# A change to a kernel

A Trainium2 kernel in raw Bass. Each change is traced through the code before it is run; then its result is given, and at the end why.

## The inputs

From the reference program:

~~~python
D_MODEL = 2048
BATCH = 1
SEQ = 256
DEPTH = 1
CHUNK = 64
D_HGRN = D_MODEL // 2
HGRN_HEAD_DIM = 128
HGRN_HEADS = D_HGRN // HGRN_HEAD_DIM
D_POOL = D_MODEL - D_HGRN
POOL_WINDOWS = (2, 4, 8, 16)
N_POOL_GROUPS = len(POOL_WINDOWS)
POOL_GROUP_DIM = D_POOL // N_POOL_GROUPS
D_IN = 4 * D_HGRN + D_POOL
D_FF = 5632
RMS_EPS = 1e-6
kernel_name = "hymba_style_hgrn2_pool_macaron_block"
_drawn_inputs = setup_inputs
def setup_inputs(seed: int = 0) -> dict:
    key = jax.random.key(seed)
    ks = jax.random.split(key, 20)
    n = jax.random.normal
    def gain(k, d):
        return 1.0 + 0.02 * n(k, (DEPTH, d), jnp.float32)
    return {
        "x": n(ks[0], (BATCH, SEQ, D_MODEL), jnp.float32),
        "ffn1_pre_g": gain(ks[1], D_MODEL),
        "ffn1_w_gate": n(ks[2], (DEPTH, D_MODEL, D_FF), jnp.float32) * D_MODEL ** -0.5,
        "ffn1_w_up": n(ks[3], (DEPTH, D_MODEL, D_FF), jnp.float32) * D_MODEL ** -0.5,
        "ffn1_w_down": n(ks[4], (DEPTH, D_FF, D_MODEL), jnp.float32) * D_FF ** -0.5,
        "ffn1_post_g": gain(ks[5], D_MODEL),
        "mix_pre_g": gain(ks[6], D_MODEL),
        "w_in": n(ks[7], (DEPTH, D_MODEL, D_IN), jnp.float32) * D_MODEL ** -0.5,
        "hgrn_lb_logits": n(ks[8], (DEPTH + 1, D_HGRN), jnp.float32),
        "hgrn_g_norm": gain(ks[9], HGRN_HEAD_DIM),
        "w_pool": n(ks[10], (DEPTH, N_POOL_GROUPS, POOL_GROUP_DIM, POOL_GROUP_DIM), jnp.float32) * POOL_GROUP_DIM ** -0.5,
        "pool_scale": gain(ks[11], D_POOL),
        "w_out": n(ks[12], (DEPTH, D_MODEL, D_MODEL), jnp.float32) * D_MODEL ** -0.5,
        "mix_post_g": gain(ks[13], D_MODEL),
        "ffn2_pre_g": gain(ks[14], D_MODEL),
        "ffn2_w_gate": n(ks[15], (DEPTH, D_MODEL, D_FF), jnp.float32) * D_MODEL ** -0.5,
        "ffn2_w_up": n(ks[16], (DEPTH, D_MODEL, D_FF), jnp.float32) * D_MODEL ** -0.5,
        "ffn2_w_down": n(ks[17], (DEPTH, D_FF, D_MODEL), jnp.float32) * D_FF ** -0.5,
        "ffn2_post_g": gain(ks[18], D_MODEL),
    }
def setup_inputs(seed=0):
    import zlib
    import numpy as np
    out = dict(_drawn_inputs(seed))
    spreads = {}
    factors = {'ffn1_pre_g': 3.28,
     'ffn1_post_g': 4.731,
     'hgrn_g_norm': 24.148,
     'pool_scale': 18.369,
     'mix_post_g': 10.977,
     'ffn2_pre_g': 18.521,
     'ffn2_post_g': 35.168}
    for name, (base, spread) in spreads.items():
        noise = np.random.default_rng([zlib.crc32(name.encode()), seed]).standard_normal(out[name].shape)
        drawn = base * np.exp(spread * noise) if base else spread * noise
        out[name] = __import__('jax').numpy.asarray(drawn.astype(out[name].dtype))
    for name, factor in factors.items():
        out[name] = (out[name] * factor).astype(out[name].dtype)
    return out
~~~

## The kernel

This version passes the check below. Parts that the changes do not touch are left out, as marked.

~~~python
import concourse.bass as bass
from concourse import mybir
from concourse.alu_op_type import AluOpType as ALU
from contextlib import ExitStack
P = 128
SEQ, D, FF = 256, 2048, 5632
TOK = SEQ // P
KC = D // P
FC = FF // P
NT = 512
FTILES = FF // NT
DN = D // NT
# ... lines 13 to 22 left out
UNITS = {1: ((0, 0), (0, 1), (1, 0), (1, 1), (0, 2), (1, 2), (0, 3), (1, 3)),
         2: ((0, 0), (1, 0), (0, 1), (1, 1), (0, 2), (1, 2), (0, 3), (1, 3))}
XCOLS = ((0, 256), (256, 512), (512, 1024), (1024, 1536), (1536, 2048))
PAIRS = (0, 1, 2, 3)
# ... lines 27 to 37 left out
NS = len(PAIRS)
UP = 16 + 2 * PLAIN * (FTILES - 1)
NQ = NS * (FTILES - 1)
# ... lines 41 to 71 left out
def vector_sums(f, j, s):
    return VQ * f + (s + 1 if j == 1 else NS + (NS - 1) * (j - 2) + s)
T2, T4, T3, T1, B22, B11, B21 = range(7)
G_FFN1, G_MIX, G_FFN2, LB0, LB1, PSC = 0, 16, 32, 48, 56, 64
VROWS = 72
VEARLY = G_MIX
TB = (4, 5, 6)
JUNK = 7
def build(nc, x_d, g1pre_d, w1g_d, w1u_d, w1d_d, g1post_d, mixpre_d, win_d, lb_d, gnorm_d,
# ... lines 81 to 102 left out
    xf = at("xf", 88, [P, NS, 2, SEQ])
    Sf = at("Sf", 96, [P, 4, NS, P])
    S_hi = at("S_hi", 136, [P, 3, NS, P], f32r)
    S_lo = at("S_lo", 142, [P, 3, NS, P], f32r)
# ... lines 107 to 118 left out
    vcol = at("vcol", 205, [P, VROWS])
# ... lines 120 to 122 left out
    mhalf = at("mhalf", 206, [P, TOK * HEADS])
    lbt = at("lbt", 206.125, [P, 6, HEADS])
    hss = at("hss", 206.375, [P, TOK, HEADS])
    hms = at("hms", 206.5, [P, TOK, HEADS])
    hrr = at("hrr", 206.625, [P, TOK, HEADS])
    yg = [{tn: at(f"yg{d}{tn[0]}{tn[1]}", kib, [P, NT]) for tn, kib in
           zip(UNITS[1] if d == 0 else UNITS[2],
               (152, 154, 200, 202, 160, 162, 164, 166) if d != 1 else (156, 158, 200, 202, 160, 162, 164, 166))}
          for d in range(3)]
    gpost = at("gpost", 176, [P, D])
    yT_hi = hT_hi
    yT_lo = hT_lo
    vrest = at("vrest", 64, [P, P])
    T = at("T", 64, [P, HEADS, SEQ])
    pooledT = at("pooledT", 64, [P, HEADS, SEQ])
    u_sb = at("u_sb", 72, [P, TOK, DH])
    qP = at("qP", 80, [P, HEADS, SEQ])
    osq = at("osq", 80, [P, TOK, DH])
    kR = at("kR", 88, [P, HEADS, SEQ])
    orn = at("orn", 88, [P, TOK, DH])
    v_sb = at("v_sb", 96, [P, TOK, DH])
    mask = at("mask", 104, [P, len(LEVELS), P])
    wp_sb = at("wp_sb", 108, [P, 8, 256])
    S = at("S", 124, [P, HEADS, 3 * P])
    sg = at("sg", 136, [P, TOK, DH])
    band = at("band", 144, [P, len(WINDOWS), SEQ + P])
    gn_sb = at("gn_sb", 150.5, [P, P])
    with ExitStack() as ctx:
        ps = [ctx.enter_context(nc.psum_tensor(f"ps{i}", [P, NT], f32)) for i in range(8)]
        def sem(name):
            return ctx.enter_context(nc.semaphore(name))
# ... lines 154 to 160 stand in the diff
        d_done, d_p1, d_post = sem("d_done"), sem("d_p1"), sem("d_post")
        h_ev = sem("h_ev")
        hi_ready, lo_ready = sem("hi_ready"), sem("lo_ready")
        w_used = sem("w_used")
        x_in = [sem(f"x_in{i}") for i in range(len(XCOLS))]
        vec_in, vrest_in, gain_in, mixw_in = sem("vec_in"), sem("vrest_in"), sem("gain_in"), sem("mixw_in")
        ident_ok, consts_ok = sem("ident_ok"), sem("consts_ok")
        vcol_tr, vcol_ok = sem("vcol_tr"), sem("vcol_ok")
        silu_ok, h_ok = sem("silu_ok"), sem("h_ok")
        h_tr, h_hi, h_lo = sem("h_tr"), sem("h_hi"), sem("h_lo")
        y_done, y_free, y_sq = sem("y_done"), sem("y_free"), sem("y_sq")
        ms_ok, r_ok = sem("ms_ok"), sem("r_ok")
        xn_ok, x_sq = sem("xn_ok"), sem("x_sq")
        x_tr, x_hi, x_lo = sem("x_tr"), sem("x_hi"), sem("x_lo")
        u_tr, u_hi, u_lo = sem("u_tr"), sem("u_hi"), sem("u_lo")
        dv, gp = sem("dv"), sem("gp")
        nat_ok, in_tr, in_ev, fk_ok = sem("nat_ok"), sem("in_tr"), sem("in_ev"), sem("fk_ok")
        lb_in, lb_exp = sem("lb_in"), sem("lb_exp")
        lev_ready, lev_done, s_last = sem("lev_ready"), sem("lev_done"), sem("s_last")
        o_done, o_sq, hms_ok, hr_ok, orn_ok = (sem(n) for n in ("o_done", "o_sq", "hms_ok", "hr_ok", "orn_ok"))
        pool_mm, pool_ev, wp_mm, yp_hi, yp_lo = (sem(n) for n in ("pool_mm", "pool_ev", "wp_mm", "yp_hi", "yp_lo"))
        yrec_ok, yr_tr, yr_hi, yr_lo = (sem(n) for n in ("yrec_ok", "yr_tr", "yr_hi", "yr_lo"))
        out_ok = sem("out_ok")
        block = ctx.enter_context(nc.Block())
        in_cols = [DH + NT * t for t in range(2)] + [NT * t for t in range(2)] + \
                  [2 * DH + NT * t for t in range(2)] + [4 * DH + NT * t for t in range(2)] + \
                  [3 * DH + NT * t for t in range(2)]
        out_kc = list(range(KC // 2, KC)) + list(range(KC // 2))
        def raw_of(g):
            return raw[:, slot(g), :] if slot(g) < RING else raw2[:, slot(g) - RING, :]
        def hi_of(g):
# ... lines 192 to 197 left out
        def _(sp):
# ... lines 199 to 205 left out
            def up(b, w):
# ... lines 207 to 210 left out
                def half(j, h):
                    i, m = half_of(j, h)
                    load(b + 16 + 2 * PLAIN * (j - 1) + h, part(m, NS + i, j))
                def sums(j, s):
                    q = NS * (j - 1) + s
# ... lines 216 to 301 left out
        def _(pool):
# ... lines 303 to 317 left out
            def group_sums(f):
                for j in range(1, FTILES - 1):
                    q = NS * j
# ... lines 321 to 370 left out
        def _(act):
            def hi(g):
# ... lines 373 to 375 left out
                nc.scalar.activation(hi_of(g), raw_of(g), ACT.Copy).then_inc(hi_ready, 1)
            def half_hi(b, j, h):
                hi(b + 16 + 2 * PLAIN * (j - 1) + h)
            def block_hi(f, j, s):
                q = NS * (j - 1) + s
                a = area(q)
                act.wait_ge(s_in[a], 32 * (NQ // 2 * f + q // 2 + 1))
                nc.scalar.activation(flat(shi[a][:, B22:B21 + 1, :]), flat(sraw[a][:, B22:B21 + 1, :]),
                                     ACT.Copy).then_inc(s_hi, 1)
            def sum_hi(f, j, s):
                q = NS * (j - 1) + s
# ... lines 387 to 390 left out
                    act.wait_ge(s_t, vector_sums(f, j, s))
                nc.scalar.activation(flat(shi[a][:, T2:T1 + 1, :]), flat(sraw[a][:, T2:T1 + 1, :]),
                                     ACT.Copy).then_inc(s_hi, 1)
            squares = {x_sq: 0, y_sq: 0}
            before = []
            def square(dst, src, signal):
                if before:
                    act.wait_ge(*before[-1])
                squares[signal] += 1
                before.append((signal, squares[signal]))
                nc.scalar.activation(ps[JUNK][:], src, ACT.Square, accum_out=dst).then_inc(signal, 1)
            def x_hi_part(step, g0, s):
                act.wait_ge(x_tr, 8 * step + s + 1)
                for c in range(2):
                    k = 2 * s + c
                    ins = nc.scalar.activation(xT_hi[:, k, :], ps[TB[s % 3]][:, c * SEQ:(c + 1) * SEQ],
                                               ACT.Copy, scale=vcol[:, g0 + k:g0 + k + 1])
                ins.then_inc(x_hi, 1)
            def x_square(n):
                for t in range(TOK):
                    square(ss[:, 0, t, n:n + 1], x[:, t, n * NT:(n + 1) * NT], x_sq)
            def unit_square(k, step, u):
                t, n = UNITS[step][u]
                act.wait_ge(xn_ok, 8 * (step - 1) + u + 1)
                square(ss[:, k, t, n:n + 1], x[:, t, n * NT:(n + 1) * NT], x_sq)
            def unit_hi(step, g0, u):
                t, n = UNITS[step][u]
                act.wait_ge(u_tr, 8 * (step - 1) + u + 1)
                act.wait_ge(xn_ok, 8 * (step - 1) + {0: 3 - step, 4: 6, 6: 8}.get(u, u + 1))
                for c in range(4):
                    k = 4 * n + c
# ... lines 422 to 427 stand in the diff
                    nc.scalar.activation(flat(hT[:, 4 * j + 2 * c:4 * j + 2 * c + 2, :]), ps[4 + c][:],
                                         ACT.Copy).then_inc(h_ev, 1)
            def hidden_hi(f, u):
                act.wait_ge(h_ev, 2 * (FTILES * f + u + 1))
                if u in (2, 3, 4):
                    act.wait_ge(dsf_ok, f + 1)
                act.wait_ge(p_done, 7 * NQ * (f + 1))
                act.wait_ge(post_ok, 8 * (FTILES - 1) * (f + 1))
                nc.scalar.activation(flat(hT_hi[:, 4 * u:4 * u + 4, :]), flat(hT[:, 4 * u:4 * u + 4, :]),
                                     ACT.Copy).then_inc(h_hi, 1)
            def down_block_hi(f, i, s):
                act.wait_ge(d_in, 32 * (DP * (2 * f + i) + s + 1))
                nc.scalar.activation(flat(shi[0][:, B22:B21 + 1, :]), flat(sraw[0][:, B22:B21 + 1, :]),
                                     ACT.Copy).then_inc(d_hi, 1)
            def down_sum_hi(f, i, s):
                act.wait_ge(d_t, DP * (2 * f + i) + s + 1)
                nc.scalar.activation(flat(shi[0][:, T2:T1 + 1, :]), flat(sraw[0][:, T2:T1 + 1, :]),
                                     ACT.Copy).then_inc(d_hi, 1)
            def down_first_product(f, i):
                act.wait_ge(d_done, 7 * (DP * (2 * f + i + 1) - 1) + 1)
                nc.scalar.activation(DU[i][0][:], ps[4][:], ACT.Copy).then_inc(d_p1, 1)
            def silu(b, j):
                f, k = (0, 0) if b == U1 else (1, 4)
                act.wait_ge(w_used, b + 16 + 2 * PLAIN * j - 1)
                if j == 0:
                    act.wait_ge(r_ok, 7 if f else 1)
                else:
                    act.wait_ge(h_tr, 2 * (FTILES * f + j))
                for t in range(TOK):
                    nc.scalar.activation(nat[:, t, :], ps[t][:], ACT.Silu,
                                         scale=rr[:, k, t:t + 1]).then_inc(silu_ok, 1)
            def first_tile(b):
                f = 0 if b == U1 else 1
                for h in range(9 if f else 0, 16):
                    hi(b + h)
                    if not f and h == 0:
                        x_hi_part(0, G_FFN1, 1)
                    if not f and h == 2:
                        x_hi_part(0, G_FFN1, 2)
                    if not f and h % 2 == 0 and 2 <= h <= 10:
                        x_hi_part(0, G_FFN1, h // 2 + 2)
                    if not f and h == 12:
                        act.wait_ge(vcol_ok, 2)
                    if not f and h in (12, 13, 14):
# ... lines 472 to 482 stand in the diff
                        x_square(3)
                    if f and h in (9, 11):
                        unit_hi(2, G_FFN2, h // 2 + 2)
                        unit_square(4, 2, h // 2 + 2)
                half_hi(b, 1, 0)
                half_hi(b, 1, 1)
                sum_hi(f, 1, 0)
            def up_tile(b, j):
                f = 0 if b == U1 else 1
                pp = (FTILES - 1) * f + j - 1
                if j == 1:
                    silu(b, 0)
                block_hi(f, j, 1)
                half_hi(b, j, 2)
                sum_hi(f, j, 1)
                half_hi(b, j, 3)
                block_hi(f, j, 2)
                half_hi(b, j, 4)
                sum_hi(f, j, 2)
                half_hi(b, j, 5)
                half_hi(b, j, 6)
                block_hi(f, j, 3)
                sum_hi(f, j, 3)
                half_hi(b, j, 7)
                hi(b + 16 + 2 * PLAIN * j)
                if j < FTILES - 1:
                    block_hi(f, j + 1, 0)
                act.wait_ge(p_done, 7 * (NQ * f + NS * j - 1) + 1)
                act.wait_ge(post_ok, 8 * pp)
                nc.scalar.activation(U[0][:], ps[4][:], ACT.Copy).then_inc(p1_ok, 1)
                hi(b + 16 + 2 * PLAIN * j + 1)
                if j < FTILES - 1:
                    sum_hi(f, j + 1, 0)
                else:
                    hidden_hi(f, 0)
                silu(b, j)
                hidden_out(f, j - 1)
                if j == FTILES - 1:
# ... lines 521 to 549 left out
            def to_mixer(k, b, g0):
                def between(t, n):
                    if (t, n) == (0, 1):
                        hi(b + 2)
                    if (t, n) == (1, 0):
                        unit_hi(1, g0, 0)
                        hi(b + 3)
                pair_last(k, 0, b, between)
                unit_hi(1, g0, 1)
                unit_hi(1, g0, 2)
                unit_hi(1, g0, 3)
                hi(b + 4)
                unit_hi(1, g0, 4)
                unit_square(k + 1, 1, 0)
                unit_square(k + 1, 1, 1)
                unit_hi(1, g0, 5)
                hi(b + 5)
                unit_square(k + 1, 1, 2)
                unit_square(k + 1, 1, 3)
                unit_hi(1, g0, 6)
                hi(b + 6)
                unit_hi(1, g0, 7)
                unit_square(k + 1, 1, 4)
                unit_square(k + 1, 1, 5)
                hi(b + 7)
                unit_square(k + 1, 1, 6)
                unit_square(k + 1, 1, 7)
                hi(b + 8)
            def to_ffn2(k, b, g0):
                def between(t, n):
                    if (t, n) == (0, 1):
                        hi(b + 2)
# ... lines 582 to 594 stand in the diff
                hi(b + 7)
                unit_square(k + 1, 2, 2)
                unit_square(k + 1, 2, 3)
                unit_hi(2, g0, 5)
                hi(b + 8)
                unit_square(k + 1, 2, 4)
                unit_square(k + 1, 2, 5)
            def down(b, d, k):
                f = 0 if b == D1 else 1
                for i in range(2):
                    for n in range(5, DL + 2) if i == 0 else range(3, DL + 1):
                        if i == 0 and n == 6:
                            act.wait_ge(dsf_ok, f + 1)
                            nc.scalar.activation(dS_hi[:].rearrange("p a b c -> p (a b c)"),
                                                 dSf[:].rearrange("p a b c -> p (a b c)"), ACT.Copy).then_inc(dshi_ok, 1)
                            hidden_hi(f, 2)
                        if i == 0 and n == 9:
                            hidden_out(f, FTILES - 1)
                        if n + 1 in DGROUP[i]:
                            down_block_hi(f, i, DGROUP[i].index(n + 1))
                        if n == DGROUP[i][-1] + 2:
                            down_first_product(f, i)
                        hi(b + DL * i + n)
                        if n + 1 in DGROUP[i]:
                            down_sum_hi(f, i, DGROUP[i].index(n + 1))
                        if i == 0 and n in HPLACE:
                            hidden_hi(f, HPLACE[n])
                    if i == 0:
                        pair_middle(k, d, b + DL, b + DL + 2)
            for row, vec in ((G_MIX, mixpre_d), (G_FFN2, g2pre_d), (LB0, lb_d), (PSC, psc_d)):
                rows = vec.rearrange("a (c p) -> (a c) p", p=P)
# ... lines 626 to 633 left out
            for p in range(SPLIT, 8 * INTILES):
# ... lines 635 to 638 left out
                if 1 <= t <= 4 and h == 4:
                    act.wait_ge(in_tr, t)
                    dst, fn = (T, ACT.Sigmoid) if t <= 2 else (qP, ACT.Copy)
# ... lines 642 to 645 left out
                if p == 65:
                    act.wait_ge(lev_done, len(LEVELS) + 2)
                    for c in range(2):
                        nc.scalar.activation(S[:, 4 * c:4 * c + 4, 2 * P:3 * P],
                                             ps[6 + c][:].rearrange("p (h t) -> p h t", h=4),
                                             ACT.Copy).then_inc(s_last, 1)
# ... lines 652 to 656 left out
                if p == 73:
                    act.wait_ge(pool_mm, 1)
                    for c in range(2):
                        nc.scalar.activation(flat(pooledT[:, 2 * c:2 * c + 2, :]), ps[4 + c][:],
                                             ACT.Copy).then_inc(pool_ev, 1)
                if p == 76:
                    act.wait_ge(wp_mm, 1)
                    for c in range(8):
                        ins = nc.scalar.activation(yT_hi[:, 8 + c, :], ps[4 + c // 2][:, SEQ * (c % 2):SEQ * (c % 2 + 1)],
                                                   ACT.Copy, scale=vcol[:, PSC + c:PSC + c + 1])
# ... lines 667 to 669 left out
                if h == 7:
# ... lines 671 to 677 left out
                    for b in range(TOK):
                        nc.scalar.activation(dst[:, b, c0:c0 + NT], ps[2 * (t % 2) + b][:],
                                             ACT.Silu if t >= 8 else ACT.Copy,
                                             scale=rr[:, 2, b:b + 1]).then_inc(nat_ok, 1)
            for i in range(2):
                for h in range(KC):
                    if i == 0 and h in (0, 4):
                        act.wait_ge(yr_tr, h // 4 + 1)
                        for c in range(2):
                            nc.scalar.activation(flat(yT_hi[:, h + 2 * c:h + 2 * c + 2, :]), ps[4 + h // 2 + c][:],
                                                 ACT.Copy).then_inc(yr_hi, 1)
# ... lines 689 to 692 left out
            to_ffn2(3, U2, G_FFN2)
# ... lines 694 to 697 left out
        def _(dve):
# ... lines 699 to 711 left out
            def block_t(f, j, s):
                q = NS * (j - 1) + s
                a = area(q)
                w = sraw[a]
                if s == 0 and j > 1:
                    dve.wait_ge(s_tp, GQ * f + j - 1)
                else:
                    dve.wait_ge(s_in[a], 32 * (NQ // 2 * f + q // 2 + 1))
                    if q >= 2:
                        dve.wait_ge(p_done, 7 * (NQ * f + q - 1))
                    link(V.tensor_tensor(w[:, T3:T1 + 1, :], w[:, T1:T1 + 1, :].broadcast_to([P, 2, NT]),
                                         w[:, B22:B11 + 1, :], ALU.subtract))
                    link(V.tensor_tensor(w[:, T2, :], w[:, B22, :], w[:, T1, :], ALU.subtract))
                    V.tensor_tensor(w[:, T4, :], w[:, B21, :], w[:, T2, :], ALU.subtract).then_inc(s_t, 1)
            def block_sums(f, j, s):
                block_t(f, j, s)
                block_lo(f, j, s)
            def block_lo(f, j, s):
                q = NS * (j - 1) + s
                a = area(q)
                w = sraw[a]
                if s or j == 1:
                    dve.wait_ge(s_t, vector_sums(f, j, s))
                dve.wait_ge(s_hi, 2 * (NQ * f + q) + 1)
                V.tensor_tensor(flat(slo[a][:, B22:B21 + 1, :]), flat(w[:, B22:B21 + 1, :]),
                                flat(shi[a][:, B22:B21 + 1, :]).bitcast(f32), ALU.subtract).then_inc(s_lo, 1)
            def sum_lo(f, j, s):
                q = NS * (j - 1) + s
                a = area(q)
                dve.wait_ge(s_hi, 2 * (NQ * f + q) + 2)
                V.tensor_tensor(flat(slo[a][:, T2:T1 + 1, :]), flat(sraw[a][:, T2:T1 + 1, :]),
                                flat(shi[a][:, T2:T1 + 1, :]).bitcast(f32), ALU.subtract).then_inc(s_lo, 1)
# ... lines 744 to 757 stand in the diff
                    link(V.tensor_tensor(Sf[:, 1], Sf[:, 0], a11, ALU.subtract))
                    V.tensor_tensor(Sf[:, 3], a12, Sf[:, 1], ALU.subtract).then_inc(sf_ok, 1)
            def token_sums_lo(f):
                dve.wait_ge(sfhi_ok, 2 * f + 1)
                V.tensor_tensor(S_lo[:].rearrange("p a b c -> p (a b c)"), Sf[:, 0:3].rearrange("p a b c -> p (a b c)"),
                                S_hi[:].rearrange("p a b c -> p (a b c)").bitcast(f32),
                                ALU.subtract).then_inc(sprep_ok, 1)
            def last_token_sum_lo(f):
                dve.wait_ge(sfhi_ok, 2 * f + 2)
                V.tensor_tensor(xT_lo[:, 0:2 * NS:2, P:2 * P], Sf[:, 3],
                                xT_hi[:, 0:2 * NS:2, P:2 * P].bitcast(f32), ALU.subtract).then_inc(sprep_ok, 1)
            def x_lo_part(step, g0, s):
                dve.wait_ge(x_hi, 8 * step + s + 1)
                for c in range(2):
                    k = 2 * s + c
                    ins = V.scalar_tensor_tensor(out=xT_lo[:, k, :], in0=ps[TB[s % 3]][:, c * SEQ:(c + 1) * SEQ],
                                                 scalar=vcol[:, g0 + k:g0 + k + 1], in1=xT_hi[:, k, :].bitcast(f32),
                                                 op0=ALU.mult, op1=ALU.subtract)
                ins.then_inc(x_lo, 1)
            def unit_lo(step, g0, u):
                t, n = UNITS[step][u]
                dve.wait_ge(u_hi, 8 * (step - 1) + u + 1)
                for c in range(4):
                    k = 4 * n + c
                    ins = V.scalar_tensor_tensor(out=xT_lo[:, k, t * P:(t + 1) * P], in0=ps[TB[u % 3]][:, c * P:(c + 1) * P],
                                                 scalar=vcol[:, g0 + k:g0 + k + 1],
                                                 in1=xT_hi[:, k, t * P:(t + 1) * P].bitcast(f32),
                                                 op0=ALU.mult, op1=ALU.subtract)
                    if c % 2:
                        ins.then_inc(u_lo, 1)
            def mean_square(k, signal, n, t0=0, t1=TOK, over=1.0):
# ... lines 789 to 850 left out
                    dve.wait_ge(silu_ok, 2 * (FTILES * f + j) + t + 1)
                    V.scalar_tensor_tensor(out=nat[:, t, :], in0=ps[2 + t][:], scalar=rr[:, k, t:t + 1],
                                           in1=nat[:, t, :], op0=ALU.mult, op1=ALU.mult).then_inc(h_ok, 1)
            def combine(f, j):
                pp = (FTILES - 1) * f + j - 1
                def add(out, a, b, products, after=None):
                    dve.wait_ge(p_done, 7 * (NQ * f + NS * j - 1) + products)
                    if after is not None:
                        dve.wait_ge(post_ok, 8 * pp + after)
                    V.tensor_tensor(out[:], a[:], b[:], ALU.add).then_inc(post_ok, 1)
                dve.wait_ge(p1_ok, pp + 1)
                add(U[1], ps[6], U[0], 2)
                add(ps[0], ps[0], U[0], 3)
                add(U[2], ps[7], U[1], 4, after=1)
                add(U[3], ps[5], U[1], 5, after=1)
                add(ps[1], ps[1], U[2], 6, after=3)
                add(U[0], ps[5], U[2], 6, after=3)
                add(ps[2], ps[2], U[3], 7, after=4)
                add(ps[3], ps[3], U[0], 7, after=6)
            def first_tile(b):
                f, k = (0, 0) if b == U1 else (1, 4)
                for h in range(9 if f else 0, 16):
                    lo(b + h)
                    if not f and h == 0:
                        x_lo_part(0, G_FFN1, 1)
                    if not f and h == 2:
                        x_lo_part(0, G_FFN1, 2)
                    if not f and h % 2 == 0 and 2 <= h <= 10:
                        x_lo_part(0, G_FFN1, h // 2 + 2)
                    if not f and h == 9:
                        dve.wait_ge(vcol_tr, 2)
# ... lines 882 to 905 stand in the diff
                if j == 1:
                    gated(b, 0)
                block_sums(f, j, 1)
                half_lo(b, j, 2)
                sum_lo(f, j, 1)
                half_lo(b, j, 3)
                block_sums(f, j, 2)
                half_lo(b, j, 4)
                sum_lo(f, j, 2)
                half_lo(b, j, 5)
                half_lo(b, j, 6)
                block_sums(f, j, 3)
                sum_lo(f, j, 3)
                half_lo(b, j, 7)
                lo(b + 16 + 2 * PLAIN * j)
                combine(f, j)
                lo(b + 16 + 2 * PLAIN * j + 1)
                if j < FTILES - 1:
                    block_sums(f, j + 1, 0)
                    sum_lo(f, j + 1, 0)
                    gated(b, j)
                else:
                    d = b + UP
                    hidden_lo(f, 0)
                    gated(b, j)
                    hidden_lo(f, 1)
                    lo(d + 2)
                    lo(d + 3)
                    lo(d + 4)
            def up(b):
                first_tile(b)
# ... lines 937 to 957 left out
            def to_mixer(k, b, g0):
                def unit(u):
                    residual(0, k, *UNITS[1][u])
# ... lines 961 to 993 left out
                lo(b + 8)
            def to_ffn2(k, b, g0):
                def unit(u):
                    residual(1, k, *UNITS[2][u])
                lo(b + 1)
                last_gain(1, 0, 0)
                token_root(1, k, 0)
                last_gain(1, 0, 1)
                dve.wait_ge(y_free, 12)
                dve.wait_ge(r_ok, 5)
                unit(0)
                last_gain(1, 1, 0)
                lo(b + 2)
                unit_lo(2, g0, 0)
                token_root(1, k, 1)
                last_gain(1, 1, 1)
                lo(b + 3)
                dve.wait_ge(r_ok, 6)
                unit(1)
                unit(2)
                unit(3)
                unit_lo(2, g0, 1)
                lo(b + 4)
                unit_lo(2, g0, 2)
                lo(b + 5)
                dve.wait_ge(y_free, 16)
                unit(4)
                unit_lo(2, g0, 3)
                lo(b + 6)
                unit(5)
                unit_lo(2, g0, 4)
                lo(b + 7)
                unit(6)
                unit(7)
                unit_lo(2, g0, 5)
                lo(b + 8)
            def tail(d, k):
                last_gain(d, 0, 0)
                for t in range(TOK):
                    token_root(d, k, t)
                    last_gain(d, t, 1)
                    dve.wait_ge(y_free, 8 * d + 6 + 2 * t)
                    dve.wait_ge(r_ok, 3 * d + 2 + t)
                    for n in range(DN):
                        residual(d, k, t, n)
                    if t == 0:
                        last_gain(d, 1, 0)
            def down(b, d):
                f = 0 if b == D1 else 1
                down_token_sums(f)
                for i in range(2):
                    for n in range(5, DL + 2) if i == 0 else range(3, DL + 1):
                        if i == 0 and n == 6:
                            down_token_sums_lo(f)
                            hidden_lo(f, 2)
                        if n == DGROUP[i][0] - 2:
                            down_block_sums(f, i, 0)
                        if n + 1 in DGROUP[i]:
                            if n + 1 > DGROUP[i][0]:
                                down_block_sums(f, i, DGROUP[i].index(n + 1))
                            down_block_lo(f, i, DGROUP[i].index(n + 1))
                        if n == DGROUP[i][-1] + 2:
                            down_combine(f, i)
                        lo(b + DL * i + n)
                        if n + 1 in DGROUP[i]:
                            down_sum_lo(f, i, DGROUP[i].index(n + 1))
                        if i == 0 and n in HPLACE:
                            hidden_lo(f, HPLACE[n])
                    if i == 0:
                        dve.wait_ge(gain_in, 16 * (d + 1))
                        pair_middle(d, b + DL, b + DL + 2)
            dve.wait_ge(vcol_tr, 1)
            V.tensor_copy(vcol[:, 0:VEARLY], ps[0][:, 0:VEARLY]).then_inc(vcol_ok, 1)
# ... lines 1067 to 1093 left out
            for p in range(SPLIT, 8 * INTILES):
                t, h = p // 8, p % 8
                if p == 7:
                    l0, l1, tmp, lb, omlb, rec = (lbt[:, n, :] for n in range(6))
                    link(V.tensor_tensor(tmp, vcol[:, LB0:LB0 + 8], vcol[:, LB1:LB1 + 8], ALU.max))
                    V.tensor_tensor(l0, vcol[:, LB0:LB0 + 8], tmp, ALU.subtract)
                    V.tensor_tensor(l1, vcol[:, LB1:LB1 + 8], tmp, ALU.subtract).then_inc(lb_in, 1)
# ... lines 1101 to 1158 left out
                if p == 77:
                    for c in range(4):
                        dve.wait_ge(yp_hi, c + 1)
                        for q in range(2):
                            n = 2 * c + q
                            ins = V.scalar_tensor_tensor(out=yT_lo[:, 8 + n, :], in0=ps[4 + c][:, SEQ * q:SEQ * (q + 1)],
                                                         scalar=vcol[:, PSC + n:PSC + n + 1],
# ... lines 1166 to 1185 left out
            to_ffn2(3, U2, G_FFN2)
# ... lines 1187 to 1190 left out
        def _(pe):
# ... lines 1192 to 1223 left out
                        for t in range(TOK):
                            ins = wide(b + h, n, t, order[h], a_hi, a_lo, skip=True,
                                       stop=h == closed and n == 1 and t == 1)
                    ins.then_inc(w_used, 1)
            def wide_end(b, order, a_hi, a_lo):
                last = len(order) - 1
                pe.wait_ge(lo_ready, b + last + 1)
                for n in range(2):
                    for h in (last - 1, last):
                        for t in range(TOK):
                            ins = wide(b + h, n, t, order[h], a_hi, a_lo, stop=h == last, skip=True)
                        if n:
                            ins.then_inc(w_used, 1)
                    if n == 0:
                        ins.then_inc(y_done, 1)
            def wide_split(b, order, a_hi, a_lo, between=None):
                last = len(order) - 1
                for t in range(TOK):
                    for n in range(2):
                        for h in range(last - SPLIT + 1, last + 1):
                            if between and t and n and h == last - SPLIT + 2:
                                between()
                            if not t and not n:
                                pe.wait_ge(lo_ready, b + h + 1)
                            ins = wide(b + h, n, t, order[h], a_hi, a_lo, stop=h == last, skip=True)
                            if t and n:
                                ins.then_inc(w_used, 1)
                        if not (t and n):
                            ins.then_inc(y_done, 1)
            def transpose_unit(step, u):
                t, n = UNITS[step][u]
# ... lines 1255 to 1260 stand in the diff
                ins.then_inc(u_tr, 1)
            def first_halves():
                transpose_unit(1, 1)
                for t in range(TOK):
                    pe.wait_ge(y_free, 5 + 2 * t)
                    for h in range(SPLIT):
                        if (t, h) in ((0, 3), (1, 0), (1, 1), (1, 2)):
                            transpose_unit(1, (h + 3) if t else 2)
                        pe.wait_ge(u_lo, 4 * t + h + 1)
                        if t == 0:
                            pe.wait_ge(lo_ready, IN + h + 1)
                        for c in range(2):
                            k = 2 * h + c
                            ins = three(ps[t][:], xT_hi[:, k, t * P:(t + 1) * P], xT_lo[:, k, t * P:(t + 1) * P],
                                        IN + h, c * NT, k == 0, False)
                        if t:
                            ins.then_inc(w_used, 1)
            def rest_of_units(h):
                if h == SPLIT:
                    transpose_unit(1, 6)
                if h == SPLIT + 1:
                    transpose_unit(1, 7)
                pe.wait_ge(u_lo, 4 * (h // 2) + 3 + h % 2)
            def both_first_halves(b):
                for t in range(TOK):
                    for h in range(SPLIT):
                        i, m = h // 2, h % 2
                        if (t, h) in ((0, 3), (1, 1), (1, 3)):
                            transpose_unit(2, 1 + 2 * t - (h == 1))
                        if i == 0:
                            pe.wait_ge(y_free, 13 + 2 * t + m)
                        if m == 0:
                            pe.wait_ge(u_lo, 16 + 2 * t + i + 1)
# ... lines 1294 to 1301 left out
            def transpose_x(s):
                if s in (0, 1, 2, 4, 6):
                    pe.wait_ge(x_in[s if s < 2 else s // 2 + 1], 16)
                if s >= 3:
                    pe.wait_ge(x_lo, s - 2)
                for c in range(2):
                    k = 2 * s + c
                    for t in range(TOK):
                        ins = nc.tensor.transpose(ps[TB[s % 3]][:, c * SEQ + t * P:c * SEQ + (t + 1) * P],
# ... lines 1311 to 1329 left out
            def first_tile(b):
                f = 0 if b == U1 else 1
                for h in range(SPLIT if f else 0, 16):
# ... lines 1333 to 1343 left out
                    if m == 0:
                        if f:
                            pe.wait_ge(u_lo, 16 + 4 * (i // 2) + 3 + i % 2)
                        else:
                            pe.wait_ge(x_lo, i + 1)
# ... lines 1349 to 1353 left out
            def product(n, q, start):
                a = area(q)
                k0 = 2 * PAIRS[q % NS]
# ... lines 1357 to 1360 left out
                if rows is None:
                    l_hi, l_lo = S_hi[:, k, q % NS, :], S_lo[:, k, q % NS, :]
# ... lines 1363 to 1366 left out
                return mm(ps[bank][:], l_lo, shi[a][:, col, :], start=False, stop=q % NS == NS - 1,
                          skip_group_check=True)
            def products(f, j, s):
                q = NS * (j - 1) + s
                pe.wait_ge(s_lo, 2 * (NQ * f + q) + 2)
                if q == 0:
                    pe.wait_ge(sprep_ok, 2 * f + 2)
# ... lines 1374 to 1377 left out
                for n in (1, 6, 2, 7, 5, 4, 3) if s == NS - 1 else (1, 2, 5, 3, 6, 7, 4):
                    product(n, q, s == 0 and n in (1, 3, 5, 6, 7)).then_inc(p_done, 1)
            def half(b, j, h):
# ... lines 1381 to 1385 left out
                for t in range(TOK):
# ... lines 1387 to 1390 left out
                    for c in range(2):
                        k = 2 * (NS + i) + c
# ... lines 1393 to 1600 left out
~~~

## The check

Each version is built for the chip and then run in the instruction-level simulator with its race detector on. The run must end, and the outputs must be finite and agree with the reference within bounds. A version can fail by a data race, a semaphore race, a deadlock, NaN or inf, wrong values, a read of memory that it has not written, or a refusal by the build. The simulator fills memory that was never written with NaN and refuses most reads of bytes that still belong to an earlier tile.

## Change 1, to the kernel above

~~~diff
--- before.py
+++ after.py
@@ -154,7 +154,8 @@
         raw_in = [sem(f"raw_in{i}") for i in range(RING + 2)]
         s_in = [sem("s_in_a"), sem("s_in_b")]
         s_t, s_tp, s_hi, s_lo = sem("s_t"), sem("s_tp"), sem("s_hi"), sem("s_lo")
-        xf_ok, sf_ok, sfhi_ok, sprep_ok = sem("xf_ok"), sem("sf_ok"), sem("sfhi_ok"), sem("sprep_ok")
+        xf_ok, u_xf = sem("xf_ok"), sem("u_xf")
+        sf_ok, sfhi_ok, sprep_ok = sem("sf_ok"), sem("sfhi_ok"), sem("sprep_ok")
         p_done, p1_ok, post_ok = sem("p_done"), sem("p1_ok"), sem("post_ok")
         d_in, d_t, d_hi, d_lo = sem("d_in"), sem("d_t"), sem("d_hi"), sem("d_lo")
         dsf_ok, dshi_ok, dslo_ok = sem("dsf_ok"), sem("dshi_ok"), sem("dslo_ok")
@@ -422,6 +423,14 @@
                     ins = nc.scalar.activation(xT_hi[:, k, t * P:(t + 1) * P], ps[TB[u % 3]][:, c * P:(c + 1) * P],
                                                ACT.Copy, scale=vcol[:, g0 + k:g0 + k + 1])
                 ins.then_inc(u_hi, 1)
+            def unit_whole(u):
+                t, n = UNITS[2][u]
+                act.wait_ge(u_tr, 8 + u + 1)
+                for c in range(4):
+                    k = 4 * n + c
+                    ins = nc.scalar.activation(xf[:, k // 2, k % 2, t * P:(t + 1) * P], ps[TB[u % 3]][:, c * P:(c + 1) * P],
+                                               ACT.Copy, scale=vcol[:, G_FFN2 + k:G_FFN2 + k + 1])
+                ins.then_inc(u_xf, 1)
             def hidden_out(f, j):
                 for c in range(2):
                     act.wait_ge(h_tr, 2 * (FTILES * f + j) + 1 + c)
@@ -472,11 +481,11 @@
                         x_square(h - 12)
                     if h == 13:
                         block_hi(f, 1, 0)
-                    if h == (15 if f else 11):
+                    if h == 11:
                         act.wait_ge(sf_ok, f + 1)
                         nc.scalar.activation(S_hi[:].rearrange("p a b c -> p (a b c)"),
                                              Sf[:, 0:3].rearrange("p a b c -> p (a b c)"), ACT.Copy).then_inc(sfhi_ok, 1)
-                    if h == (15 if f else 11):
+                    if h == 11:
                         act.wait_ge(w_used, b + 2 * NS)
                         nc.scalar.activation(xT_hi[:, 0:2 * NS:2, P:2 * P], Sf[:, 3], ACT.Copy).then_inc(sfhi_ok, 1)
                     if not f and h == 14:
@@ -582,13 +591,17 @@
                     if (t, n) == (1, 0):
                         unit_hi(2, g0, 0)
                         hi(b + 3)
+                        unit_whole(0)
                 pair_last(k, 1, b, between)
                 unit_hi(2, g0, 1)
                 hi(b + 4)
+                unit_whole(1)
                 unit_hi(2, g0, 2)
                 hi(b + 5)
+                unit_whole(2)
                 unit_hi(2, g0, 3)
                 hi(b + 6)
+                unit_whole(3)
                 unit_square(k + 1, 2, 0)
                 unit_square(k + 1, 2, 1)
                 unit_hi(2, g0, 4)
@@ -744,14 +757,11 @@
             def token_sums(f, part):
                 a11, a12, a21, a22 = (xf[:, :, c, t * P:(t + 1) * P] for t in range(TOK) for c in range(2))
                 if part == 0:
-                    if f:
-                        dve.wait_ge(u_lo, 24)
-                    else:
-                        dve.wait_ge(x_lo, NS)
+                    dve.wait_ge(x_lo, NS)
                     V.tensor_tensor(xf[:].rearrange("p n c t -> p (n c) t"), xT_hi[:, 0:2 * NS, :].bitcast(f32),
                                     xT_lo[:, 0:2 * NS, :].bitcast(f32), ALU.add).then_inc(xf_ok, 1)
                 if part == 1:
-                    dve.wait_ge(xf_ok, f + 1)
+                    dve.wait_ge(*((u_xf, 4) if f else (xf_ok, 1)))
                     V.tensor_tensor(Sf[:, 2], a21, a11, ALU.subtract)
                     link(V.tensor_tensor(Sf[:, 0], a21, a22, ALU.add))
                 if part == 2:
@@ -882,24 +892,21 @@
                         V.tensor_copy(vcol[:, VEARLY:VROWS], ps[JUNK][:, 0:VROWS - VEARLY]).then_inc(vcol_ok, 1)
                     if not f and h in (7, 8, 9):
                         token_sums(f, h - 7)
-                    if not f and h == 11:
+                    if h == (12 if f else 11):
                         token_sums_lo(f)
-                    if not f and h == 15:
+                    if h == 15:
                         last_token_sum_lo(f)
                     if f and h in (9, 11):
                         unit_lo(2, G_FFN2, h // 2 + 2)
-                    if f and h in (11, 12, 13):
-                        token_sums(f, h - 11)
-                    if h == (14 if f else 13):
+                    if f and h in (9, 10):
+                        token_sums(f, h - 8)
+                    if h == 13:
                         block_t(f, 1, 0)
-                    if h == (15 if f else 14):
+                    if h == 14:
                         block_lo(f, 1, 0)
                 half_lo(b, 1, 0)
                 mean_square(k, x_sq, 24 if f else 8)
                 half_lo(b, 1, 1)
-                if f:
-                    token_sums_lo(f)
-                    last_token_sum_lo(f)
                 sum_lo(f, 1, 0)
             def up_tile(b, j):
                 f = 0 if b == U1 else 1
@@ -1255,6 +1262,8 @@
                 pe.wait_ge(xn_ok, 8 * (step - 1) + u + 1)
                 if 8 * (step - 1) + u >= 3:
                     pe.wait_ge(u_lo, 16 * (step - 1) + 2 * (u - 2))
+                if step == 2 and 3 <= u < 7:
+                    pe.wait_ge(u_xf, u - 2)
                 for c in range(4):
                     k = 4 * n + c
                     ins = nc.tensor.transpose(ps[TB[u % 3]][:, c * P:(c + 1) * P], x[:, t, k * P:(k + 1) * P], ident[:])
~~~

### Trace

1. The hunks, in order.
 a. Semaphore `u_xf` is added and the declaration line is split.
 b. New ACT routine `unit_whole(u)` reads `ps[TB[u % 3]]` and `vcol`, writes `xf`, and increments `u_xf`.
 c. ACT `first_tile`: both Sf roundings move from h = 15 to h = 11 when f = 1 (`S_hi`, `xT_hi`, `sfhi_ok`).
 d. ACT `to_ffn2`: `unit_whole(0..3)` are inserted after `hi(b+3)` to `hi(b+6)`.
 e. DVE `token_sums`: the f = 1 arm of part 0 goes, and part 1 waits on `u_xf` 4 instead of `xf_ok` 2.
 f. DVE `first_tile`: for f = 1 the sums move to h = 9, 10, their low parts to 12 and 15, and the block sums to 13 and 14.
 g. PE `transpose_unit`: for step 2, u = 3..6, a wait on `u_xf` is added.

2. Coverage of `xf`. `UNITS[2]` begins (0,0), (1,0), (0,1), (1,1). With `k = 4 * n + c`, units 0 and 1 write k = 0..3 and units 2 and 3 write k = 4..7, each for t = 0 and t = 1. `xf[:, k // 2, k % 2, t*P:(t+1)*P]` is therefore filled over indices 0..3 × 0..1 × 256 columns. The removed add went through `"p n c t -> p (n c) t"`, so row k sat at (k//2, k%2), the same place. The value is the PSUM transpose times `vcol[:, G_FFN2 + k]`, which is what hi + lo rebuilt. The layout and the numbers agree.

3. Legality. ACT reads fp32 PSUM with a [P,1] scale, exactly as in `unit_hi`, and writes fp32 SBUF. Columns G_FFN2.. of `vcol` are among those DVE copied before `vcol_ok` 2, which ACT waited for at h = 12 of the first FFN. These operands are in order.

4. Who else holds bytes 88–96 KiB? `xf` is 4·2·256·4 = 8 KiB. `kR` and `orn` share the address. Could `orn` still be read in `to_ffn2`? ACT waits `yr_tr` in the output projection before it, and that transpose follows the normalised result, so `orn` is spent. The first FFN's reads of `xf` are DVE's, in `token_sums`, and ACT waited for `sf_ok` 1 after them at h = 11 of the first FFN. The address of `hT_hi` (which is `yT_hi`) is in an omitted line. No printed line puts live output-projection data at 88–96.

5. PSUM reuse. Unit u uses bank 4 + u%3. Transpose 3 overwrites bank 4, which `unit_whole(0)` reads: it waits `u_xf >= 1`. Transposes 4, 5 and 6 wait for 2, 3 and 4, matching whole units 1, 2 and 3. Transpose 7 overwrites unit 4's bank, which has no whole read, and it waits `u_lo` 16+10 = 26, past unit 4. Each write after read is closed by its own count. `u_xf` has one incrementing engine, so its counts are unambiguous.

6. Is there a cycle through the new PE waits? ACT order is unit_hi 0, hi b+3, whole 0, …, unit_hi 1, hi b+4, whole 1, unit_hi 2, hi b+5, whole 2, unit_hi 3, hi b+6, whole 3, …, unit_hi 4. Whole u waits only for `u_tr` 8+u+1, already passed by unit_hi u. Transpose 3 needs whole 0, two units ahead of unit_hi 3; transpose 6 needs whole 3, ahead of unit_hi 6. No cycle arises.

7. `first_tile`, f = 1, h = 9..15. DVE at h = 9 does lo, `unit_lo` 6, then part 1 with `u_xf >= 4`, which ACT met in `to_ffn2`. At h = 10 part 2 raises `sf_ok` to 2. ACT at h = 11 waits `sf_ok` 2; DVE's h = 10 needs only ACT's h ≤ 10 and unit_hi 6, issued at ACT's h = 9.
 ACT then waits `w_used >= b + 8` before unit_hi 7. Can PE's eighth half depend on unit 7? The wait at i = 3 is 16 + 4·1 + 3 + 1 = 24, units 0 to 3 only; unit 7 is needed only for a later pair. The omitted PE lines place later transposes, and transpose 7 itself needs `u_lo` 26, from unit 4, and `xn_ok` 16, from DVE's `unit(7)` in `to_ffn2`. No loop is seen.

8. Overwriting `xT_hi[:, 0:8:2, P:2P]` at h = 11. Its readers are PE halves 0..7, covered by `w_used` b+8, and DVE's `unit_lo` for units 0..3, covered because PE waited `u_lo` 24 before halves 6 and 7, the last of those. The removed part 0 was the only other reader printed. DVE's `xT_lo` store at h = 15 waits `sfhi_ok` 4, which ACT increments after the same `w_used` wait.

9. Removed waits. The lost `u_lo` 24 guarded the hi + lo read, which is gone. `xf_ok` now stops at 1; its only printed waiter asks for 1 with f = 0. `sfhi_ok` still goes 3 then 4, and DVE's `token_sums_lo` (3) and `last_token_sum_lo` (4) still precede `sum_lo`. `sprep_ok` reaches 4, as `pe.wait_ge(sprep_ok, 2 * f + 2)` asks.
 `Sf` is written by DVE with `link` between part 1 and part 2. ACT reads it after `sf_ok`.

10. Block sums. `block_t` at h = 13 waits `s_in` and touches only columns T2..T1; ACT's `block_hi` at h = 13 reads the B columns, so a concurrent read is harmless. `block_lo` at h = 14 waits `s_t` and `s_hi` 2·NQ+1, which ACT's h = 13 supplies before any later DVE signal is needed.

11. Same-bank reads by two engines. DVE's `unit_lo(u)` is released by `u_hi` and reads bank 4 + u%3; ACT's `unit_whole(u)` reads that bank too, after one `hi`. Does any line order the two? None does: `unit_whole` waits `u_tr`, not `u_lo`. Both only read, so no bytes change. The Trainium skill's PSUM page says, however, that ScalarE and VectorE reading one bank and quadrant at the same time do collide on the chip. Whether the race detector here counts two reads is the open point. As an ordinary memory race, with at least one write, this is none.

12. Weighing. Counts, coverage, reuse of banks 4–6 and the tile-loop order all close. The riskiest new access is `unit_whole` reading a transpose bank: against PE it is closed by `pe.wait_ge(u_xf, u - 2)`; against DVE's reads nothing closes it. The forecast is a pass, with a PSUM bank conflict between ACT and DVE as the main way it would fail.

Verdict before the run: it passes the check (chance of passing: 69 in 100).

### Result

The version failed with a data race.

~~~text
PsumBankConflict: PSUM bank conflict (core 0): DVE READ(ps4) and the earlier Activation READ(ps4) both use PSUM bank 4, partitions 0-31, and nothing orders them: the earlier instruction is Activation instruction #591 and engine DVE is only synchronized with Activation instructions through #586.
Prior Instruction I-2986 : ACT Activation out=[dt.float32@xf_64_set+768:[[2048, 128], [1, 128]]] in=[dt.float32@ps4_set+384:[[512, 128], [1, 128]], 0, dt.float32@vcol_89_set+35:[[72, 128], [1, 1]], 0] func=ActivationFunctionType.Copy  update:S[u_xf]++1
Current Instruction I-5578 : DVE TensorScalarPtr wait:S[u_hi]>=9 out=[dt.float32r@xT_lo_73_set:[[4096, 128], [1, 128]]] in=[dt.float32@ps4_set:[[512, 128], [1, 128]], dt.float32@vcol_89_set+32:[[72, 128], [1, 1]], dt.float32@xT_hi_72_set:[[4096, 128], [1, 128]]] op0=AluOpType.mult reverse0=False op1=AluOpType.subtract reverse1=False apply_transpose=False is_tensor_scalar_addr=False is_scalar_tensor_tensor=True is_tensor_tensor_scan=False negate_second_output=False 
~~~

## Trying a fix

Step 11 found this fault. I-2986 is `unit_whole(0)` reading `ps4` for `u_xf`. I-5578 is `unit_lo(2, g0, 0)`, whose `u_hi` 9 covers only the earlier `unit_hi`. Units 1 to 3 have the same gap and need an order between ACT and DVE.

~~~diff
--- before.py
+++ after.py
@@ -427,4 +427,5 @@
                 t, n = UNITS[2][u]
                 act.wait_ge(u_tr, 8 + u + 1)
+                act.wait_ge(u_lo, 16 + 2 * (u + 1))
                 for c in range(4):
                     k = 4 * n + c
@@ -592,6 +593,6 @@
                         unit_hi(2, g0, 0)
                         hi(b + 3)
-                        unit_whole(0)
                 pair_last(k, 1, b, between)
+                unit_whole(0)
                 unit_hi(2, g0, 1)
                 hi(b + 4)
~~~

The counts 18, 20, 22 and 24 place each whole read after both halves of the same `unit_lo`, while `u_xf` still holds the next transpose. `unit_whole(0)` now follows `pair_last`, because `last_gain(1, 1, 0)` stands before `unit_lo` 0 on DVE and likely needs an ACT square. Every printed DVE need of `unit_lo` 1 to 3 is met earlier on ACT. A cycle through left-out lines, or a hidden conflict over `xf` bytes, remains the risk. Chance of passing: 84 in 100.

The patched version passed the check.

The run confirms that the `u_lo` wait closes the conflict and that both it and the moved call leave no deadlock; the patched version was not run on a chip. This cures the fault and keeps the change. It gives up the overlap of each `unit_whole` with the `unit_lo` of the same unit. The move of `unit_whole(0)` rests on a guess at the left-out `last_gain` and `pair_last`, and no run tested it alone.

## Why change 1 failed

Two engines that read one PSUM bank in the same 32-partition quadrant need an order between them, although neither writes. The check's message applies this rule. The PSUM page of the Trainium skill gives it for the chip: such reads at once raise `PSUM_COLLISION` and mostly return wrong data. Before the change, ScalarE's only read between two transposes was `unit_hi`, and `u_hi` ordered `unit_lo` after it.

The trace in hindsight. Step 11 found the pair and the missing order, and recalled that two reads collide on the chip. It then argued "Both only read, so no bytes change" and left the detector's treatment as "the open point". The page it had just cited counts reads against reads and says that colliding reads mostly return wrong data, so unchanged bytes in the bank do not make the pair safe. Step 12 repeated "nothing closes it" and still forecast a pass. Step 10 says that `block_t` touches only columns T2..T1. It writes only those, but it also reads the B columns. ScalarE's `block_hi` only reads them, so this slip has no part in the failure.

Step 5 holds for the transposes: for u = 3 to 6 the waits are 1 to 4. It checked writes after reads and did not ask about the other reader. In the patched version `unit_whole` waits for `u_lo` at 16 + 2(u + 1), so ScalarE's second read comes after VectorE's of the same unit, and the `u_xf` wait still holds back the next transpose of that bank.

To carry over. When a change adds a ScalarE read of a PSUM bank that VectorE also reads, look for a semaphore that orders the two reads: unordered reads of one bank and quadrant are a conflict even though neither writes.
